# A change to a kernel

A Trainium2 kernel in raw Bass. Each change is traced through the code before it is run; then its result is given, and at the end why.

## The inputs

From the reference program:

~~~python
D_MODEL = 1024
BATCH = 1
SEQ = 512
DEPTH = 2
HEAD_DIM = 64
GM_GROUPS = 4
GM_CHUNK = 128
GM_WIDTH = GM_GROUPS * HEAD_DIM
DA_HEADS = 4
DA_QK_DIM = HEAD_DIM // 2
DA_V_DIM = HEAD_DIM
DA_QK_WIDTH = DA_HEADS * 2 * DA_QK_DIM
DA_WIDTH = DA_HEADS * DA_V_DIM
NSA_HEADS = 8
NSA_KV_GROUPS = 2
NSA_WIDTH = NSA_HEADS * HEAD_DIM
NSA_KV_WIDTH = NSA_KV_GROUPS * HEAD_DIM
CMP_LEN = 32
CMP_STRIDE = 16
CMP_HIDDEN = 256
SLC_LEN = 64
SLC_TOPK = 16
WIN = 512
FORCE_BONUS = 1000.0
Q_BLOCK = 128
SLC_Q_BLOCK = 64
D_FF = 2816
ROPE_THETA = 10000.0
EPS = 1e-6
N_MOD = 9
D_MIX = GM_WIDTH + DA_WIDTH + NSA_WIDTH
IN_WIDTHS = (GM_WIDTH, GM_WIDTH,
             DA_QK_WIDTH, DA_QK_WIDTH, DA_WIDTH,
             NSA_WIDTH, NSA_KV_WIDTH, NSA_KV_WIDTH, NSA_KV_WIDTH,
             NSA_KV_WIDTH, NSA_KV_WIDTH, NSA_KV_WIDTH, 3 * NSA_HEADS)
D_IN = 2 * GM_WIDTH + 2 * DA_QK_WIDTH + DA_WIDTH + NSA_WIDTH + 6 * NSA_KV_WIDTH + 3 * NSA_HEADS
DEPTH_2 = 1
D_MIX_2 = D_MODEL
def setup_inputs(seed=0):
    out = dict(first_inputs(seed))
    for name, value in second_inputs(seed + 1).items():
        if name != "x":
            out[name + "_2"] = value
    return out
def setup_inputs(seed=0):
    import zlib
    import numpy as np
    out = dict(_drawn_inputs(seed))
    spreads = {}
    factors = {'gm_ln_g': 5.217, 'da_lambda': 8.0, 'da_sub_g': 4.984, 'nsa_cmp_pe': 28.253}
    for name, (base, spread) in spreads.items():
        noise = np.random.default_rng([zlib.crc32(name.encode()), seed]).standard_normal(out[name].shape)
        drawn = base * np.exp(spread * noise) if base else spread * noise
        out[name] = __import__('jax').numpy.asarray(drawn.astype(out[name].dtype))
    for name, factor in factors.items():
        out[name] = (out[name] * factor).astype(out[name].dtype)
    return out
~~~

## The kernel

This version passes the check below. Parts that the changes do not touch are left out, as marked.

~~~python
import math
from contextlib import ExitStack
import numpy as np
import concourse.bass as bass
from concourse import mybir
F32 = mybir.dt.float32
U32 = mybir.dt.uint32
F32R = mybir.dt.float32r
BF16 = mybir.dt.bfloat16
ALU = mybir.AluOpType
ACT = mybir.ActivationFunctionType
X = mybir.AxisListType.X
P = 128
# ... lines 14 to 16 left out
KD = D // P
TT = S // P
FF = 2816
KF = FF // P
HD = 64
# ... lines 22 to 28 left out
PH = 8
NSEL = PH * TOP
C_IDENT, C_ONES, C_BLK, C_MASK, C_ROTD, C_ROTN = 0, 128, 256, 384, 512, 640
# ... lines 32 to 39 left out
class Chain:
    def __init__(self, eng, sem, passed=None):
        self.eng, self.sem, self.base, self.n, self.passed = eng, sem, 0, 0, passed
# ... lines 43 to 45 left out
    def add(self, ins):
        ins.then_inc(self.sem, 1)
        self.n += 1
    def wait(self):
        self.eng.wait_ge(self.sem, self.base + self.n)
        if self.passed is not None:
            self.eng.sem_inc(self.passed, 1)
    def clear(self):
        self.eng.sem_clear(self.sem)
# ... lines 55 to 74 left out
        self.before, self.now = None, None
# ... lines 76 to 85 left out
        self.before = self.now
# ... lines 87 to 96 left out
def mod_dot(nc, T, dve, M, row, prod, out, d):
    dve.wait_ge(M["m_dot"], d + 1)
    nc.vector.tensor_tensor_reduce(prod, row, T.crow[:, :], 1.0, 0.0, ALU.mult, ALU.add, out).then_inc(M["m_dot"], 1)
TRIO = 3
GROUP = 4
def first_products(nc, T, wrow, own, xr, hh, hl, v, prod, ps, psD, psE):
    third, fourth, sq, line, acc = own
    M = T.sems.take(nc, "first", "lc_c lc_col lc_silu lc_const lc_x*2 lc_par lc_rest m_pre n_acc m_wide*8 m_row*8 m_dot m_ch m_bg m_line m_flat "
                            "m_turn m_shift n_sq n_sum n_root n_rstd n_xr n_gain n_hi n_v n_lo w_in*6 w_hi w_lo")
    raws = [T.wraw[:, 0], T.wraw[:, 1], third[:, :], fourth[:, :]]
    shift, gain, above = T.mod[:, 0:8], T.gain[:, 0:8], T.mod[:, 8:16]
    wide = [wrow[:, 4 * g:4 * g + 4].rearrange("p a d -> p (a d)").rearrange("p (c n) -> p c n", c=KD) for g in range(2)]
    turned = (ps[:, TRIO], psD[:, 0])
    part = T.eps[:, 13:14]
    with nc.Block() as block:
        @block.sync
        def _(sp):
            def group(g, q):
                sp.dma_start(wide[g][:, 2 * q:2 * q + 2], T.d["adaw"][g, :, 2 * q:2 * q + 2]).then_inc(M["m_wide"][4 * g + q], 16)
            def row(k):
                sp.dma_start(wrow[:, 8 + k], T.d["ada"][0, 4 + k // 2][:, k % 2]).then_inc(M["m_row"][k], 16)
            def weights(n):
# ... lines 119 to 138 stand in the diff
                sp.wait_ge(M["w_lo"], n - 3)
                sp.dma_start(T.wraw[:, n - 4], T.d["wts"][n]).then_inc(M["w_in"][n], 16)
            sp.dma_start(T.par[:, P_LNG:], T.d["par"][0][:, P_LNG:]).then_inc(M["lc_rest"], 16)
            sp.dma_start(T.q1[:, :], T.d["q1"]).then_inc(M["lc_rest"], 16)
            for n in (4, 5):
                sp.wait_ge(M["w_in"][n], 16)
            sp.wait_ge(M["lc_rest"], 32)
        @block.scalar
# ... lines 147 to 154 stand in the diff
                act.wait_ge(M["lc_x"][k // 4], 16)
                if k >= 3:
                    act.wait_ge(M["n_acc"], k - 2)
                nc.scalar.activation(sq[:, k % 2] if k else acc[:, :], T.xT[:, k], ACT.Square).then_inc(M["n_sq"], 1)
# ... lines 159 to 161 left out
            def round_weights(n):
                act.wait_ge(M["w_in"][n], 16)
                nc.scalar.activation(T.whi[:, n], raws[n], ACT.Copy).then_inc(M["w_hi"], 1)
            def high(k):
                act.wait_ge(M["m_shift"], k // GROUP + 1)
# ... lines 167 to 171 left out
                    act.wait_ge(M["n_lo"], k - 1)
                nc.scalar.activation(v[:, k % 2], xr[:, k], ACT.Identity, scale=gain[:, k:k + 1],
                                     bias=shift[:, k:k + 1]).then_inc(M["n_v"], 1)
            for k in range(KD):
# ... lines 176 to 187 stand in the diff
        @block.tensor
        def _(pe):
            def dots(g):
                for c in range(KD):
                    pe.wait_ge(M["m_wide"][4 * g + c // 2], 16)
                    at = 32 * (c % 4)
                    mm = nc.tensor.matmul(psD[at:at + 32, g], T.ccol[:, c:c + 1].to_broadcast([P, 32]), wide[g][:, c],
                                          start=c < 4, stop=c >= 4, skip_group_check=True)
                mm.then_inc(M["m_line"], 1)
            def turn(g):
                pe.wait_ge(M["m_flat"], g + 1)
                for k in range(GROUP):
                    mm = nc.tensor.matmul(turned[g][:, k:k + 1], line[:, g, k * P:(k + 1) * P], part, start=True, stop=True,
                                          skip_group_check=True)
                mm.then_inc(M["m_turn"], 1)
            def trio(k):
                w = slice(k * P, (k + 1) * P)
                pe.wait_ge(M["n_hi"], k + 1)
                for j in range(TRIO):
                    nc.tensor.matmul(ps[:, j], T.whi[:, j, w], hh[:, k], start=k == 0, stop=False)
                    nc.tensor.matmul(ps[:, j], T.wlo[:, j, w], hh[:, k], start=False, stop=False)
                pe.wait_ge(M["n_lo"], k + 1)
# ... lines 210 to 230 stand in the diff
            link.add(nc.vector.memset(T.eps[:, 0:1], EPS))
            link.add(nc.vector.memset(T.eps[:, 1:2], LN_EPS))
            link.add(nc.vector.memset(part, 1.0 / 32))
            link(nc.vector.memset(T.zero[:, :], 0.0))
            def dot(k):
                dve.wait_ge(M["m_row"][k], 16)
                mod_dot(nc, T, dve, M, wrow[:, 8 + k], prod, T.raw[:, KD + k:KD + k + 1], k)
            def moved(g):
                c = slice(GROUP * g, GROUP * g + GROUP)
                dve.wait_ge(M["m_turn"], g + 1)
                nc.vector.tensor_tensor(shift[:, c], turned[g][:, 0:GROUP], T.par[:, P_BADA + GROUP * g:P_BADA + GROUP * g + GROUP],
                                        ALU.add).then_inc(M["m_shift"], 1)
            def slope(k):
                dve.wait_ge(M["m_dot"], k + 2)
                nc.vector.scalar_tensor_tensor(gain[:, k:k + 1], T.raw[:, KD + k:KD + k + 1], T.par[:, P_NG + k:P_NG + k + 1],
                                               above[:, k:k + 1], ALU.mult, ALU.add).then_inc(M["n_gain"], 1)
            def scaled(k):
                nc.vector.tensor_tensor(xr[:, k], T.xT[:, k], T.psN[:, :], ALU.mult).then_inc(M["n_xr"], 1)
            def low(k):
                dve.wait_ge(M["n_v"], k + 1)
                nc.vector.tensor_tensor(hl[:, k], v[:, k % 2], hh[:, k].bitcast(F32), ALU.subtract).then_inc(M["n_lo"], 1)
            def rest(n):
                dve.wait_ge(M["w_hi"], n + 1)
                nc.vector.tensor_tensor(T.wlo[:, n], raws[n], T.whi[:, n].bitcast(F32), ALU.subtract).then_inc(M["w_lo"], 1)
            for k in range(1, KD):
                dve.wait_ge(M["n_sq"], k + 1)
                if k >= 2:
# ... lines 258 to 281 stand in the diff
            rest(3)
    T.sems.leave()
S_SEMS = "w_in*2 w_hi w_lo w_mm "
Q_SEMS = "n_sq n_acc n_sum n_root n_rstd "
class Stream:
    def __init__(self, nc, T, M, first):
        self.nc, self.T, self.M, self.first = nc, T, M, first
    def ahead(self, sp=None, act=None, pool=None, pe=None):
        if sp is not None:
            for j in range(2):
                sp.sem_inc(self.M["w_in"][j], 32)
        if act is not None:
            act.sem_inc(self.M["w_hi"], 3)
        if pool is not None:
            pool.sem_inc(self.M["w_lo"], 5)
        if pe is not None:
            pe.sem_inc(self.M["w_mm"], 4)
    def load(self, sp, i, j):
        sp.wait_ge(self.M["w_lo"], i * 4 + j + 1)
# ... lines 301 to 307 left out
    def rest(self, pool, i, j):
        pool.wait_ge(self.M["w_hi"], i * 4 + j + 1)
        self.nc.gpsimd.tensor_tensor(self.T.wlo[:, j % 4], self.T.wraw[:, j % 2], self.T.whi[:, j % 4].bitcast(F32),
                                     ALU.subtract).then_inc(self.M["w_lo"], 1)
# ... lines 312 to 317 left out
    def slices(self, pe, i, j, out, xh, xl, k0, kt, first, last, x_split):
        pe.wait_ge(self.M["w_lo"], i * 4 + j + 3)
# ... lines 320 to 327 left out
    def pair(self, pe, out, xh, xl, x_hi, x_lo, n=0, done=0, order=range(KD)):
        pe.wait_ge(self.M["w_lo"], n + 4)
# ... lines 330 to 341 left out
def keep_busy(nc, T, pe, out, n, width=S):
    for _ in range(n):
        nc.tensor.matmul(out[:, 0:width], T.const[:, C_IDENT:C_IDENT + P], T.const[:, 0:width], start=True, stop=True,
                         skip_group_check=True)
HALVES = (slice(0, S // 2), slice(S // 2, S))
class Sums:
    def __init__(self, nc, T, M, acc, sq, ps):
        self.nc, self.T, self.M, self.acc, self.sq, self.ps = nc, T, M, acc, sq, ps
# ... lines 350 to 370 left out
            mm = token_sums(self.nc, self.T, self.ps, self.sq[:, (KD - 1) % 2], False, a == 1, range(2 * a, 2 * a + 2))
        mm.then_inc(self.M["n_sum"], 1)
    def root(self, act):
        act.wait_ge(self.M["n_sum"], 1)
# ... lines 375 to 381 stand in the diff
    for t in tiles:
# ... lines 383 to 399 stand in the diff
def norm_split(nc, T, M, u, hi, lo, gain, shift, act=None, dve=None):
    slots = u.shape[1]
    for k in range(KD + 1):
        if act is not None and k < KD:
            act.wait_ge(M["n_u"], k + 1)
            nc.scalar.activation(hi[:, k], u[:, k % slots], ACT.Identity, bias=shift[:, k:k + 1]).then_inc(M["n_hi"], 1)
        if dve is not None:
            if k < KD:
                if slots == 2 and k >= 2:
                    dve.wait_ge(M["n_lo"], k - 1)
                nc.vector.scalar_tensor_tensor(u[:, k % slots], T.xT[:, k], gain[:, k:k + 1], T.psN[:, :],
# ... lines 411 to 421 left out
FFN_SEMS = (N_SEMS + S_SEMS + Q_SEMS + "f_silu f_prod f_ahi f_act f_res f_par f_ch f_lam f_exp f_pre "
            "m_row*3 m_early*2 m_dot m_raw")
LAYER_T = 2 * FFN_T + PROJ_T + OUT_T
def ffn(nc, T, layer, which):
# ... lines 426 to 431 left out
    EARLY = 0 if which else 7
    ahead = which and layer + 1 < L
    col0, dots = (0, 16 * ahead) if which else (16 + 4 * EARLY, 56 - 4 * EARLY)
# ... lines 435 to 437 left out
    with ExitStack() as ctx:
# ... lines 439 to 452 left out
        with ExitStack() as c2:
            psE = c2.enter_context(nc.psum_tensor("m0_psE" + T.tag + str(which), [P, S], F32))
        c3 = ctx.enter_context(ExitStack())
        c3.enter_context(nc.sbuf_tensor("f_hold" + T.tag + str(which), [P, 2 * (KF - KL), S], F32R))
# ... lines 457 to 460 left out
        with ExitStack() as c2:
            c2.enter_context(nc.sbuf_tensor("m0_hold" + T.tag + str(which), [P, KD, S], F32))
# ... lines 463 to 470 left out
        if begun:
            first_products(nc, T, wrow0, own, xr0, hh, hl, sg, a32[:, :, :].rearrange("p a t -> p (a t)"), ps, psD, psE)
        M = T.sems.take(nc, f"ffn{which}", FFN_SEMS)
        W = Stream(nc, T, M, layer * LAYER_T + (FFN_T + PROJ_T + OUT_T if which else 0))
        Q = Sums(nc, T, M, a32[:, 0], sg, T.psN)
        norm = (nc, T, M, sg, hh, hl, gain, shift)
        with nc.Block() as block:
            @block.sync
            def _(sp):
                T.sems.zero_before(sp)
                W.ahead(sp=sp)
                if begun:
                    for j in range(2):
                        sp.sem_inc(M["w_in"][j], 16)
                if EARLY:
                    def early(i, tiles):
                        for j in tiles:
                            W.load(sp, i, j)
                        for g in range(2):
                            sp.wait_ge(M["m_dot"], i * 4 + 2 * g - 1)
# ... lines 491 to 505 left out
                for o in range(KD):
                    while rows < dots // 2 and 2 * rows < sum(split[:o + 1]):
                        if rows < 3:
                            sp.wait_ge(M["w_mm"], UP + 4)
                        else:
                            sp.wait_ge(M["m_dot"], 4 * EARLY + 2 * (rows - 3) + 3)
# ... lines 512 to 520 left out
            def _(pool):
                W.ahead(pool=pool)
                if begun:
                    pool.sem_inc(M["w_lo"], 1)
                    for j in range(3):
                        W.rest(pool, 1, j)
                with pool.Fori(int(begun), KF // 2) as i:
                    W.rest(pool, i, 3)
                    for j in range(3):
                        W.rest(pool, i + 1, j)
                for o in range(KD):
                    for n in range(UP + 3 + 3 * o, UP + 6 + 3 * o):
                        W.rest(pool, n // 4, n % 4)
# ... lines 534 to 536 left out
            def _(act):
                W.ahead(act=act)
                if begun:
                    act.sem_inc(M["w_hi"], 1)
                else:
                    norm_split(*norm, act=act)
                def silu(i, g):
                    act.wait_ge(M["w_mm"], i * 4 + 2 * g + 5)
                    act.wait_ge(M["f_prod"], i * 2 + g + 1)
                    nc.scalar.activation(sg[:, g], ps[:, 2 * g], ACT.Silu).then_inc(M["f_silu"], 1)
# ... lines 547 to 567 left out
            def _(pe):
                W.ahead(pe=pe)
                if begun:
                    pe.sem_inc(M["w_mm"], TRIO)
                else:
                    keep_busy(nc, T, pe, ps[:, 3], 2)
# ... lines 574 to 590 left out
                keep_busy(nc, T, pe, psD[:, 0], 4, P)
                Q.spread(pe)
            @block.vector
            def _(dve):
                dve.sem_inc(M["f_prod"], 2)
                if not begun:
                    norm_split(*norm, dve=dve)
                dve.sem_inc(M["m_dot"], 1)
# ... lines 599 to 606 left out
                if EARLY:
                    with dve.Fori(0, EARLY) as i:
# ... lines 609 to 614 left out
                        dve.wait_ge(M["m_dot"], i * 4 + 5)
# ... lines 616 to 634 left out
                for o in range(KD):
# ... lines 636 to 641 left out
                    if o == 2 and not which:
                        dve.wait_ge(M["f_exp"], 1)
                        link(nc.vector.tensor_tensor(lt[:, 2:3], lt[:, 0:1], lt[:, 1:2], ALU.subtract))
                        link(nc.vector.tensor_tensor(T.lam[:, 0:1], lt[:, 2:3],
                                                     T.const[:, C_LAM + 2 * layer:C_LAM + 2 * layer + 1], ALU.add))
                        link(nc.vector.tensor_tensor(T.lam[:, 1:2], T.par[:, P_SUBG:P_SUBG + 1],
                                                     T.const[:, C_LAM + 2 * layer + 1:C_LAM + 2 * layer + 2], ALU.mult))
                    if o == KD - 1:
                        dve.wait_ge(M["m_dot"], 4 * EARLY + dots + 1)
# ... lines 651 to 665 left out
def proj_mix(nc, T, layer):
    with ExitStack() as ctx:
        M = T.sems.take(nc, "proj_mix", N_SEMS + S_SEMS + "p_rope p_wt p_hi p_lo p_tmm p_tout z_act z_dve "
                                "r_w r_rot r_t1 r_rope r_ch r_var r_root r_tri r_vn r_gelu r_sq r_sg r_y r_sig "
                                "c_w1 c_pe c_zero c_mm1 c_silu c_turn c_hid c_mm2 c_k c_rot")
# ... lines 671 to 707 left out
        with nc.Block() as block:
# ... lines 709 to 729 left out
            def _(pool):
# ... lines 731 to 749 left out
                pool.wait_ge(M["w_lo"], 5 + 3)
# ... lines 751 to 754 left out
                pool.wait_ge(M["w_lo"], 7 + 3)
# ... lines 756 to 764 left out
            def _(act):
# ... lines 766 to 779 left out
                for s in range(ROPE0 + 1, PROJ_T + 1):
# ... lines 781 to 792 left out
                    if s == 11:
                        act.wait_ge(M["c_mm1"], 1)
                        act.wait_ge(M["c_zero"], 5)
                        for kv in range(2):
                            rows = slice(64 * kv, 64 * kv + 2 * NC)
                            nc.scalar.activation(act_rows[rows], hidden[rows], ACT.Silu).then_inc(M["c_silu"], 1)
# ... lines 799 to 890 left out
            def _(dve):
# ... lines 892 to 913 left out
                nc.vector.tensor_copy(T.maskb[:, 0:P], T.const[:, C_IDENT:C_IDENT + P]).then_inc(M["c_zero"], 1)
                nc.vector.tensor_copy(T.maskb[:, P:2 * P], T.const[:, C_MASK:C_MASK + P]).then_inc(M["c_zero"], 1)
# ... lines 916 to 987 left out
def soft_attention(nc, T):
# ... lines 989 to 1008 left out
    with ExitStack() as ctx:
        M = T.sems.take(nc, "soft_attention", "a_s a_nm a_e a_rc a_pr a_ch a_t a_te a_td a_pv a_o "
                                "a_cs a_cm a_ce a_cp a_ct a_cte a_gate b_sq b_sum b_mean b_root b_wide b_mm b_y")
# ... lines 1012 to 1025 left out
        inv = sb("a_inv", [P, 16])
        nlam = sb("a_nlam", [P, 8])
        wide = sb("a_wide", [P, 16, HD])
# ... lines 1029 to 1035 left out
        with nc.Block() as block:
# ... lines 1037 to 1202 left out
            def _(dve):
# ... lines 1204 to 1217 left out
                def weights(g):
                    da, t, i, s = place(g)
                    q = g % SLOTS
                    dve.wait_ge(M["a_e"], 2 * g + 2)
                    if da:
                        n = P * (i + 1)
                        first = 8 * t + 2 * i + s
                        link(nc.vector.reciprocal(rc[:, q, 1:2], sm[:, q, 1:2]))
                        link(nc.vector.tensor_scalar(rc[:, q, 1:2], rc[:, q, 1:2], nlam[:, 0:1],
                                                     den[:, first:first + 1], ALU.mult, ALU.mult))
                        nc.vector.scalar_tensor_tensor(pb[:, q, 0, 0:n], pb[:, q, 1, 0:n], rc[:, q, 1:2],
                                                       pb[:, q, 0, 0:n], ALU.mult, ALU.add).then_inc(M["a_pr"], 1)
                    else:
                        nc.vector.reciprocal(rc[:, q], sm[:, q]).then_inc(M["a_rc"], 1)
# ... lines 1232 to 1268 left out
                def da_mean():
# ... lines 1270 to 1272 left out
                    nc.vector.tensor_tensor(root[:, :], root[:, :], inv[:, :], ALU.mult).then_inc(M["b_mean"], 1)
# ... lines 1274 to 1310 left out
        M = T.sems.take(nc, "out_proj", S_SEMS + Q_SEMS + "x_hi x_lo o_res o_pre")
# ... lines 1312 to 1377 left out
def second_mix(nc, T):
# ... lines 1379 to 1396 left out
    with ExitStack() as ctx:
        M = T.sems.take(nc, "second_mix", S_SEMS + "x_f x_hi x_lo p_wt v_tmm z_act z_dve "
                                "v_w v_pad v_diag v_ch v_conv v_dmm v_dc v_win v_pool v_mu v_cen v_sq v_var v_root v_rcp "
                                "v_nrm v_sc v_y k_c k_s k_sig k_scan k_w k_t k_te k_pv k_o "
                                "o_first o_piv o_low o_res n_acc n_sqa l_part l_mu l_msb l_cen l_cp l_sq l_sum l_var l_pre l_root n_rstd")
# ... lines 1402 to 1447 left out
        with nc.Block() as block:
# ... lines 1449 to 1461 left out
            def _(pe):
# ... lines 1463 to 1474 left out
                def turn(un):
                    hd, t, r, i, cols = place(un)
                    pe.wait_ge(M["k_w"], un + 1)
                    if un >= 2:
                        pe.wait_ge(M["k_te"], un - 1)
                    for k in range(i + 1):
                        mm = nc.tensor.transpose(psT[:, un % 2, k * P:(k + 1) * P],
                                                 take[:, hd % 2, starts[i] + k * P:starts[i] + (k + 1) * P], ident)
                    mm.then_inc(M["k_t"], 1)
# ... lines 1484 to 1580 left out
            def _(act):
# ... lines 1582 to 1663 left out
                for a in range(2):
                    act.wait_ge(M["v_nrm"], a + 1)
                    nc.scalar.activation(h[:, a], h[:, a], ACT.Silu, scale=q1[:, Q_NG + a:Q_NG + a + 1],
# ... lines 1667 to 1683 left out
            def _(pool):
# ... lines 1685 to 1690 left out
                W.rest(pool, 0, 3)
                W.rest(pool, 1, 0)
                for s in range(2, NZ2 + 1):
                    W.rest(pool, (s + 3) // 4, (s + 3) % 4)
# ... lines 1695 to 1706 left out
                for o in range(KD):
                    n = NZ2 + 4 + o
                    if n < MIX_T + 3:
                        W.rest(pool, n // 4, n % 4)
# ... lines 1711 to 1720 left out
            def _(dve):
                link = Chain(dve, M["v_ch"])
                def low(k, n):
                    dve.wait_ge(M["x_hi"], KD + n + 1)
                    nc.vector.tensor_tensor(xl[:, k], y[:, k], xh[:, k].bitcast(F32), ALU.subtract).then_inc(M["x_lo"], 1)
# ... lines 1726 to 1728 left out
                def weigh(un):
# ... lines 1730 to 1733 left out
                    nc.vector.tensor_tensor_scan(c[:, 0:n][:, ::-1], stay[:, hd % 2, cols][:, ::-1], one[:, 0:1].to_broadcast([P, n]),
# ... lines 1735 to 1741 left out
                for k in range(KD + 1):
                    if k < KD:
                        nc.vector.scalar_tensor_tensor(T.xT[:, k], T.xT[:, k], q1[:, Q_FG + k:Q_FG + k + 1],
                                                       T.psN[:, :], ALU.mult, ALU.mult).then_inc(M["x_f"], 1)
# ... lines 1746 to 1750 left out
                nc.vector.tensor_scalar(maskb[:, P:2 * P], T.const[:, C_STRICT:C_STRICT + P], 1.0, -NEG, ALU.subtract,
# ... lines 1752 to 1754 left out
                for s in range(3, NZ2 + 1):
# ... lines 1756 to 1791 left out
                    if s == 11:
# ... lines 1793 to 1795 left out
                        for n, rows, a in parts:
                            inv = T.const[rows, C_INVC + 16 * a:C_INVC + 16 * a + 16]
                            link.add(nc.vector.scalar_tensor_tensor(pooled[rows, a], sums[n][rows, a, PADP:], inv[:, 15:16],
                                                                    pin[rows, a, PADP:], ALU.mult, ALU.subtract))
                            link.add(nc.vector.tensor_tensor(first[rows, a], sums[n][rows, a, PADP:PADP + 16], inv,
# ... lines 1801 to 1823 left out
                for n, k in enumerate(ORDER[:4]):
                    low(k, n)
# ... lines 1826 to 1831 left out
                for n, k in enumerate(ORDER):
                    if n >= 4:
                        low(k, n)
# ... lines 1835 to 1858 left out
                nc.vector.tensor_tensor(acc, acc, T.xT[:, KD - 1], ALU.add).then_inc(M["n_acc"], 1)
                dve.wait_ge(M["l_sum"], 1)
                nc.vector.tensor_copy(mu2, colmu).then_inc(M["l_var"], 1)
                dve.wait_ge(M["l_var"], 1)
# ... lines 1863 to 1869 stand in the diff
        T.sems.leave()
def flat(tile, row, size, at=0):
    whole = tile[:, :, :].rearrange("p m k -> p (m k)")
    at = row * tile.shape[-1] + at
    return whole[:, at:at + size] if isinstance(row, int) else whole[:, bass.ds(at, size)]
def choose_some(nc, T, B, link, n, at):
    a, full = slice(at, at + 8), [P, 8, TOP]
    iota = T.const[:, C_IOTA:C_IOTA + TOP].unsqueeze(1).to_broadcast(full)
# ... lines 1878 to 1881 left out
    for m in range(2):
        link.add(nc.vector.tensor_tensor(eq[:, m], B["partf"][:, m, a].unsqueeze(2).to_broadcast(full), iota,
                                         ALU.is_equal))
    link.wait()
    for m in range(2):
        link.add(nc.vector.tensor_tensor(eq[:, m], eq[:, m], B["ti"][:, m].unsqueeze(1).to_broadcast(full), ALU.mult))
# ... lines 1888 to 1892 left out
def choose_first(nc, T, B, link, dve, M):
    full = [P, TOP, TOP]
    link.add(nc.vector.tensor_tensor(B["cand"].rearrange("p (a b) -> p a b", b=TOP),
                                     T.topv[:, 0].unsqueeze(2).to_broadcast(full),
                                     T.topv[:, 1].unsqueeze(1).to_broadcast(full), ALU.add))
# ... lines 1898 to 1901 left out
    dve.sem_inc(M["h_some"], 1)
    link(nc.vector.match_replace(B["rest"], B["best"][:, 0:8], B["cand"], -3e38))
    link(nc.vector.max(B["best"][:, 8:16], B["rest"]))
    nc.vector.tensor_scalar(B["dif"], B["best"], B["best"][:, 0:1], None, ALU.subtract).then_inc(M["h_dif"], 1)
    link(nc.vector.max_index(B["pos"][:, 8:16], B["best"][:, 8:16], B["rest"]))
    choose_some(nc, T, B, link, 0, 8)
    dve.sem_inc(M["h_some"], 1)
    choose_gates(nc, T, B, link, dve, M, 0)
def choose_gates(nc, T, B, link, dve, M, n):
# ... lines 1911 to 1914 left out
    dve.sem_inc(M["h_pick"], 1)
def choose_best(nc, T, B, link, M, n):
    full = [P, TOP, TOP]
    link.add(nc.vector.tensor_tensor(B["cand"].rearrange("p (a b) -> p a b", b=TOP),
                                     flat(T.topv, 2 * n, TOP).unsqueeze(2).to_broadcast(full),
                                     flat(T.topv, 2 * n + 1, TOP).unsqueeze(1).to_broadcast(full), ALU.add))
# ... lines 1921 to 1923 left out
    link(nc.vector.match_replace(B["rest"], B["best"][:, 0:8], B["cand"], -3e38))
    link(nc.vector.max(B["best"][:, 8:16], B["rest"]))
    link(nc.vector.max_index(B["pos"][:, 8:16], B["best"][:, 8:16], B["rest"]))
    nc.vector.tensor_scalar(B["dif"], B["best"], B["best"][:, 0:1], None, ALU.subtract).then_inc(M["h_dif"], 1)
def choose_pick(nc, T, B, link, dve, M, n):
# ... lines 1929 to 1933 left out
    iota = T.const[:, C_IOTA:C_IOTA + TOP].unsqueeze(1).to_broadcast(full)
    for m in range(2):
        link.add(nc.vector.tensor_tensor(eq[:, m], B["partf"][:, m].unsqueeze(2).to_broadcast(full), iota,
                                         ALU.is_equal))
    link.wait()
    for m in range(2):
        link.add(nc.vector.tensor_tensor(eq[:, m], eq[:, m], B["ti"][:, m].unsqueeze(1).to_broadcast(full),
# ... lines 1941 to 1948 left out
AHEAD = (8, 9, 10, 11, 12)
class Queries(Stream):
    def at(self, n):
        return n % 4 if n < 4 else n % 2
    def raw(self, n):
        if n in AHEAD[0:2]:
            return self.T.kept[:, n - AHEAD[0], 8:16].rearrange("p (a c) m -> p a (c m)", a=4)
        if n == AHEAD[2]:
            return self.T.diag[:, :, 2:4].rearrange("p s k m -> p s (k m)")
        if n == AHEAD[3]:
            return self.T.const[:, C_ONES:C_ONES + D].rearrange("p (a b) -> p a b", a=4)
        if n == AHEAD[4]:
            return self.T.tops[:, :, TT * PH:2 * TT * PH].rearrange("p i m k -> p i (m k)")
        return self.T.wraw[:, n % 2].rearrange("p (a b) -> p a b", a=4)
    def load(self, sp, n):
        src = self.T.d["wts"][self.first + n].rearrange("p (a b) -> p a b", a=self.raw(n).shape[1])
        if n in AHEAD:
            sp.dma_start(self.raw(n), src).then_inc(self.M["w_ahead"][n - AHEAD[0]], 16)
        else:
            sp.wait_ge(self.M["w_lo"], n + 1)
            sp.dma_start(self.raw(n), src).then_inc(self.M["w_in"][n % 2], 16)
    def round(self, act, n):
        if n in AHEAD:
            act.wait_ge(self.M["w_ahead"][n - AHEAD[0]], 16)
        else:
            apart = sum(1 for a in AHEAD if a < n and a % 2 == n % 2)
# ... lines 1975 to 1978 left out
    def rest(self, pool, n):
        pool.wait_ge(self.M["w_hi"], n + 1)
        hi = self.T.whi[:, self.at(n)].rearrange("p (a b) -> p a b", a=self.raw(n).shape[1])
        lo = self.T.wlo[:, self.at(n)].rearrange("p (a b) -> p a b", a=self.raw(n).shape[1])
        self.nc.gpsimd.tensor_tensor(lo, self.raw(n), hi.bitcast(F32), ALU.subtract).then_inc(self.M["w_lo"], 1)
    def part(self, pe, n, out, xh, xl, k0, k1):
        if k0 == 0:
            pe.wait_ge(self.M["w_lo"], n + 3)
# ... lines 1987 to 1990 left out
def peer(nc, T):
    NQ2 = 2 * PH
# ... lines 1993 to 2007 left out
    with ExitStack() as ctx:
        M = T.sems.take(nc, "peer", S_SEMS + f"w_ahead*5 x_t x_n x_hi x_lo e_keys e_q e_q0 e_s0 e_s1 e_sc e_sv e_top e_ch e_x e_xo x_c x_cp g_uv*{LOW + TOPS + OWN + SPARE} "
                                "g_dot g_gelu g_w g_diag g_mm g_ln g_wide g_lnp g_al g_ch g_st g_cp g_rt g_fin g_out g_end h_dif h_exp h_pick h_some")
# ... lines 2011 to 2013 left out
        dot, wgt, diag, aid = T.dot, T.wgt, T.diag, T.aid
        rest, st, mv = T.rest, T.st, T.mv
# ... lines 2016 to 2022 left out
        slots = ([T.low[:, i] for i in range(LOW)] + [T.top[:, i] for i in range(TOPS)]
                 + [T.own[:, i] for i in range(OWN)] + [spare[:, i] for i in range(SPARE)])
        early = [own0 + i for i in range(OWN)] + [2, 4] + [spare0 + i for i in range(SPARE)]
        EARLY = len(early)
# ... lines 2027 to 2039 left out
        banks = ((T.psN[:, :], psF[:, 0]), (psF[:, 1], psF[:, 2]))
        psX = psF[:, 1:3]
        ident = T.const[:, C_IDENT:C_IDENT + P]
        def landed(eng, j):
            eng.wait_ge(M["g_uv"][slot_of[j]], 16 * turn_of[j] + 16)
        with nc.Block() as block:
            @block.sync
            def _(sp):
# ... lines 2048 to 2054 stand in the diff
                sp.wait_ge(M["g_fin"], TT - 1)
                landed(sp, TOTAL - 1)
                for t in range(TT - 1):
                    sp.dma_start(T.d["out"][t], xtok[:, t]).then_inc(M["g_out"], 16)
# ... lines 2059 to 2063 left out
            def _(pool):
# ... lines 2065 to 2067 left out
                def gather(j):
# ... lines 2069 to 2077 left out
                    elif slot_of[j] < own0:
                        pool.wait_ge(M["w_mm"], (4 if j < FIRST else NQ2) + 4)
# ... lines 2080 to 2083 left out
                W.rest(pool, 3)
                W.rest(pool, 4)
                for j in range(OWN):
                    gather(j)
                W.rest(pool, 5)
                for j in range(OWN, EARLY):
                    gather(j)
                W.rest(pool, 6)
                for j in range(EARLY, TOTAL):
                    n, at = divmod(j - EARLY + PAIR, ROWS)
                    if at == 0 and STEP0 + n + 1 < NQ2 and n > 0:
                        W.rest(pool, STEP0 + n + 1)
                    gather(j)
            @block.tensor
            def _(pe):
# ... lines 2099 to 2114 left out
                def turn(n):
                    t, half = divmod(n, 2)
                    pe.wait_ge(M["x_n"], 4 * half + 4)
                    if n >= 2:
                        pe.wait_ge(M["e_xo"], n - 1)
                    for k in range(4):
                        mm = nc.tensor.transpose(psX[:, half, k * P:(k + 1) * P],
                                                 T.xT[:, 4 * half + k, t * P:(t + 1) * P], ident)
                    mm.then_inc(M["e_x"], 1)
# ... lines 2124 to 2127 left out
                def widen(a):
                    pe.wait_ge(M["g_ln"], 16)
                    pe.wait_ge(M["e_q"], NQ2)
                    if a:
                        pe.wait_ge(M["e_sv"], NQ2)
                        pe.wait_ge(M["e_top"], NQ2)
                    for k in range(4):
                        one = T.const[0:8, C_IDENT + 4 * a + k:C_IDENT + 4 * a + k + 1].to_broadcast([8, P])
                        mm = nc.tensor.matmul((psQ, psS)[a][:, k // 2, k % 2 * 256:k % 2 * 256 + 256], one, lnrow, start=True,
                                              stop=True)
                    mm.then_inc(M["g_wide"], 1)
# ... lines 2139 to 2167 left out
                turn(0)
                turn(1)
                for n in range(2, STEP0):
# ... lines 2171 to 2176 left out
                    turn(2 * n - 2)
                    turn(2 * n - 1)
                for n in range(STEP0, NQ2):
# ... lines 2180 to 2195 left out
                scores(NQ2 - 1)
                for s in range(PER * (NQ2 - STEP0), LOOPS):
                    experts(s)
                for a in range(2):
                    widen(a)
# ... lines 2201 to 2208 left out
            def _(act):
# ... lines 2210 to 2228 left out
                def weights(s):
                    j0, size = sets[s]
                    act.wait_ge(M["g_dot"], j0 + size)
                    nc.scalar.activation(dot[:, s % 4, 0:size], dot[:, s % 4, 0:size],
                                         ACT.Gelu_apprx_tanh).then_inc(M["g_gelu"], 1)
                    act.wait_ge(M["g_gelu"], s + 1)
                    act.wait_ge(M["h_pick"], j0 // TOP + 1)
                    for k in range(size):
                        at = j0 % TOP + k
                        nc.scalar.activation(wgt[:, s % 4, k:k + 1], dot[:, s % 4, k:k + 1], ACT.Copy,
                                             scale=T.gates[:, j0 // TOP, at:at + 1]).then_inc(M["g_w"], 1)
                    act.wait_ge(M["g_w"], j0 + size)
                    if s >= 4:
                        act.wait_ge(M["g_mm"], sum(sets[s - 4]))
                    for k in range(size):
                        nc.scalar.activation(diag[:, s % 4, k], ident, ACT.Copy,
                                             scale=wgt[:, s % 4, k:k + 1]).then_inc(M["g_diag"], 1)
# ... lines 2246 to 2275 left out
                weights(0)
                keep(3)
                W.round(act, 6)
                weights(1)
                weights(2)
                exponents(1)
                weights(3)
                keep(4)
                for n in range(STEP0 + 1, NQ2 + 1):
                    s = PER * (n - STEP0)
                    query(n - 1)
                    if n + 1 < NQ2:
                        W.round(act, n + 1)
                    weights(s)
                    weights(s + 1)
                    if n % 2 == 0:
                        keep(n - 1)
                    weights(s + 2)
# ... lines 2294 to 2297 left out
                    for i in range(3, PER):
                        weights(s + i)
                for s in range(PER * (NQ2 - STEP0 + 1), ASETS):
                    weights(s)
                for n in range(FIRST // TOP, GROUPS):
# ... lines 2303 to 2307 left out
                    for s in fours(n):
                        weights(s)
# ... lines 2310 to 2318 left out
            def _(dve):
                link = Chain(dve, M["e_ch"])
                all_kept = scores_kept[:, :, :, :].rearrange("p t n m -> p (t n) m")
                def best(at, sc):
# ... lines 2323 to 2325 left out
                    for i, m in enumerate(at):
                        link.add(nc.vector.match_replace(rest[:, i], T.topv[:, m, 0:8], sc[i], -3e38))
# ... lines 2328 to 2336 left out
                def fresh(n):
                    dve.wait_ge(M["e_sc"], n + 1)
                    best((n, NQ2 + n), [psS[:, n % 2, t * P:(t + 1) * P] for t in range(2)])
                    dve.sem_inc(M["e_top"], 1)
# ... lines 2341 to 2350 left out
                def dots(s):
                    j0, size = sets[s]
                    if j0 == 0:
                        dve.wait_ge(M["e_xo"], 2)
                    if j0 == PH * TOP:
                        dve.wait_ge(M["e_xo"], 2 * TT)
                    if s >= 4:
                        dve.wait_ge(M["g_w"], sum(sets[s - 4]))
                    for k in range(size):
                        j = j0 + k
                        u = slots[slot_of[j]][:, 0:D]
                        landed(dve, j)
                        nc.vector.tensor_tensor_reduce(u, u, xtok[:, j // (PH * TOP)], 1.0, 0.0, ALU.mult, ALU.add,
                                                       dot[:, s % 4, k:k + 1]).then_inc(M["g_dot"], 1)
                def final(t):
# ... lines 2366 to 2379 left out
                    dve.sem_inc(M["g_cp"], 1)
# ... lines 2381 to 2401 left out
                for k in range(KD + 1):
# ... lines 2403 to 2405 left out
                    if k < KD:
# ... lines 2407 to 2412 left out
                        nc.vector.tensor_tensor(tmp[:, k % 2], T.xT[:, k], T.psN[:, :], ALU.mult).then_inc(M["x_t"], 1)
# ... lines 2414 to 2425 left out
                dve.sem_inc(M["e_top"], 2)
# ... lines 2427 to 2458 left out
                def four(n, q, t):
                    dve.wait_ge(M["g_w"], n * TOP + FOUR * (q + 1) - TOP)
                    for k in range(FOUR):
# ... lines 2462 to 2464 left out
                        nc.vector.tensor_tensor_reduce(u, u, xtok[:, t], 1.0, 0.0, ALU.mult, ALU.add,
                                                       dot[:, (LOOPS + q) % 4, k:k + 1]).then_inc(M["g_dot"], 1)
# ... lines 2467 to 2474 left out
                dve.wait_ge(M["e_sv"], NQ2)
# ... lines 2476 to 2491 left out
def build(nc, d):
    T = Tensors()
    T.d = d
    T.sems = Handover()
    with ExitStack() as ctx:
        sb = lambda n, s: ctx.enter_context(nc.sbuf_tensor(n, s, F32))
        T.const = sb("const", [P, C_ALL])
        T.xT = sb("xT", [P, KD, S])
        T.q1 = sb("q1", [P, Q_ALL])
        T.eps = sb("eps", [P, 16])
        T.zero = sb("zero", [P, P])
        with ExitStack() as cw:
# ... lines 2504 to 2509 left out
            T.psN = ctx.enter_context(nc.psum_tensor("psN", [P, S], F32))
# ... lines 2511 to 2545 left out
        T.low = sb("g_low", [P, 5, 2 * D])
        sb("g_hold", [P, 2 * S + TT * D + 4096 + SLOTS_OWN * 2 * D + 2048 + 2048 + 1024 + 3072 + 256 + 128 + small])
        T.top = sb("g_top", [P, 4, 2 * D])
# ... lines 2549 to 2552 left out
        T.crow = s1("crow", [P, D])
        T.par = s1("par", [P, P_ALL])
        T.mod = s1("mod", [P, 80])
        T.gain = s1("gain", [P, 32])
        T.raw = s1("raw", [P, 112])
        T.lam = s1("lam", [P, 16])
        T.ccol = s1("ccol", [P, 64])[:, 0:KD]
# ... lines 2560 to 2579 left out
def constants():
# ... lines 2581 to 2589 left out
    for at, cos, sin, half in ((C_ROTD, C_COSD, C_SIND, 16), (C_ROTN, C_COSN, C_SINN, 32)):
        inv = np.float32(10000.0) ** (-np.arange(half, dtype=np.float32) / np.float32(half))
# ... lines 2592 to 2594 left out
        low = p % (2 * half) < half
# ... lines 2596 to 2703 left out
~~~

## The check

Each version is built for the chip and then run in the instruction-level simulator with its race detector on. The run must end, and the outputs must be finite and agree with the reference within bounds. A version can fail by a data race, a semaphore race, a deadlock, NaN or inf, wrong values, a read of memory that it has not written, or a refusal by the build. The simulator fills memory that was never written with NaN and refuses most reads of bytes that still belong to an earlier tile. The race detector takes semaphore waits and drains, with what follows from them, as order. Queue order serves between TensorE's matmuls and transposes, except in the row-tile case below; on another engine it does not order a compute instruction's write after an earlier compute instruction's read, whatever the distance. It also counts as data races, when nothing orders them, two engines on one PSUM bank and 32-partition quadrant, reads included; two matmuls from different row tiles of one tiling mode into one bank and quadrant; and two Pool instructions in which different Q7 cores both read or both write the same 16 partitions, the cores being counted from each operand's start partition. A wait on an engine's compute instruction covers its earlier compute instructions. Most reads of SBUF or PSUM bytes last written under another tensor's name are refused, padding included.

## Change 1, to the kernel above

~~~diff
--- before.py
+++ after.py
@@ -119,20 +119,23 @@
                 sp.dma_start(raws[n], T.d["wts"][n]).then_inc(M["w_in"][n], 16)
             def x(a):
                 sp.dma_start(T.xT[:, 4 * a:4 * a + 4], T.d["xT"][:, 4 * a:4 * a + 4]).then_inc(M["lc_x"][a], 16)
+            x(0)
             sp.dma_start(T.ccol[:, :], T.d["ccol"]).then_inc(M["lc_col"], 16)
+            sp.dma_start(T.const[:, :], T.d["const"]).then_inc(M["lc_const"], 16)
+            x(1)
             sp.dma_start(T.crow[:, :], T.d["c"]).then_inc(M["lc_c"], 16)
-            sp.dma_start(T.const[:, :], T.d["const"]).then_inc(M["lc_const"], 16)
-            x(0)
-            x(1)
             for q in range(4):
                 group(0, q)
-            for n in range(TRIO):
-                weights(n)
+            weights(0)
+            row(0)
+            weights(1)
             sp.dma_start(T.par[:, 0:P_LNG], T.d["par"][0][:, 0:P_LNG]).then_inc(M["lc_par"], 16)
-            row(0)
+            weights(2)
+            row(1)
+            row(2)
             for q in range(4):
                 group(1, q)
-            for k in range(1, KD):
+            for k in range(3, KD):
                 row(k)
             weights(3)
             for n in (4, 5):
@@ -147,8 +150,6 @@
         def _(act):
             act.wait_ge(M["lc_col"], 16)
             nc.scalar.activation(T.ccol[:, :], T.ccol[:, :], ACT.Silu).then_inc(M["lc_silu"], 1)
-            act.wait_ge(M["lc_c"], 16)
-            nc.scalar.activation(T.crow[:, :], T.crow[:, :], ACT.Silu).then_inc(M["lc_silu"], 1)
             act.wait_ge(M["m_ch"], 4)
             nc.scalar.activation(T.eps[:, 12:13], T.eps[:, 0:1], ACT.Sqrt).then_inc(M["m_pre"], 1)
             def square(k):
@@ -176,12 +177,15 @@
                 square(k)
             act.wait_ge(M["n_sum"], 1)
             nc.scalar.activation(T.root[:, :], T.psN[:, 0:TT], ACT.Sqrt, bias=T.eps[:, 0:1]).then_inc(M["n_root"], 1)
+            act.wait_ge(M["lc_c"], 16)
+            nc.scalar.activation(T.crow[:, :], T.crow[:, :], ACT.Silu).then_inc(M["lc_silu"], 1)
+            round_weights(0)
             flat_line(0)
-            for n in range(TRIO):
+            for n in range(1, TRIO):
                 round_weights(n)
             for k in range(KD):
                 high(k)
-                if k == 2:
+                if k == 3:
                     flat_line(1)
                 if k == 6:
                     round_weights(3)
@@ -210,21 +214,25 @@
                 for j in range(TRIO):
                     nc.tensor.matmul(ps[:, j], T.whi[:, j, w], hl[:, k], start=False, stop=k == KD - 1)
             pe.wait_ge(M["lc_const"], 16)
-            keep_busy(nc, T, pe, psE, 10)
+            keep_busy(nc, T, pe, psE, 5)
             pe.wait_ge(M["n_acc"], KD - 1)
             token_sums(nc, T, T.psN, acc, True, True).then_inc(M["n_sum"], 1)
+            keep_busy(nc, T, pe, psE, 1)
+            spread(nc, T, pe, M["n_rstd"], T.psN).then_inc(M["n_rstd"], 1)
             pe.wait_ge(M["lc_silu"], 1)
             dots(0)
-            spread(nc, T, pe, M["n_rstd"], T.psN).then_inc(M["n_rstd"], 1)
             turn(0)
-            keep_busy(nc, T, pe, psE, 8)
+            keep_busy(nc, T, pe, psE, 2)
+            for n in range(TRIO - 1):
+                pe.wait_ge(M["w_lo"], n + 1)
+                keep_busy(nc, T, pe, psE, 2 - n)
             pe.wait_ge(M["w_lo"], TRIO)
             for k in range(KD):
+                trio(k)
+                if k == 2:
+                    dots(1)
                 if k == 3:
                     turn(1)
-                trio(k)
-                if k == 1:
-                    dots(1)
         @block.vector
         def _(dve):
             link = Chain(dve, M["m_ch"])
@@ -258,24 +266,29 @@
                     dve.wait_ge(M["n_acc"], k - 1)
                 nc.vector.tensor_tensor(acc[:, :], acc[:, :], sq[:, k % 2], ALU.add).then_inc(M["n_acc"], 1)
             dve.wait_ge(M["n_root"], 1)
-            widen(nc, T, dve, M["n_rstd"])
-            dve.wait_ge(M["n_rstd"], 4)
-            for k in range(KD):
+            invert(nc, T, M["n_rstd"])
+            dve.wait_ge(M["lc_silu"], 2)
+            dve.sem_inc(M["m_dot"], 1)
+            dve.wait_ge(M["n_rstd"], 2)
+            for k in range(5):
                 scaled(k)
-                if k >= KD - TRIO:
-                    rest(k - KD + TRIO)
+            dot(0)
+            rest(0)
+            scaled(5)
+            rest(1)
             dve.wait_ge(M["lc_par"], 16)
             nc.vector.scalar_tensor_tensor(above, T.par[:, P_BADA + 8:P_BADA + 16], 1.0, T.par[:, P_NG:P_NG + 8], ALU.add,
                                            ALU.mult).then_inc(M["m_bg"], 1)
             moved(0)
             dve.wait_ge(M["m_bg"], 1)
-            dve.wait_ge(M["lc_silu"], 2)
-            dve.sem_inc(M["m_dot"], 1)
-            for k in range(KD):
+            slope(0)
+            rest(2)
+            for k in range(1, KD):
                 dot(k)
                 slope(k)
-                if k:
-                    low(k - 1)
+                low(k - 1)
+                if k in (1, 2):
+                    scaled(5 + k)
                 if k == 3:
                     moved(1)
             low(KD - 1)
@@ -375,7 +388,7 @@
         self.nc.scalar.activation(self.T.root[:, :], self.ps[:, 0:TT], ACT.Sqrt, bias=self.T.eps[:, 0:1]).then_inc(self.M["n_root"], 1)
     def rstd(self, dve):
         dve.wait_ge(self.M["n_root"], 1)
-        widen(self.nc, self.T, dve, self.M["n_rstd"])
+        invert(self.nc, self.T, self.M["n_rstd"])
     def spread(self, pe):
         spread(self.nc, self.T, pe, self.M["n_rstd"], self.T.psN)
 def token_sums(nc, T, out, x, first, last, tiles=range(TT)):
@@ -383,17 +396,12 @@
         mm = nc.tensor.matmul(out[:, t:t + 1], x[:, t * P:(t + 1) * P], T.const[:, C_ONES:C_ONES + 1],
                               start=first and t == 0, stop=last and t == TT - 1, skip_group_check=True)
     return mm
-def widen(nc, T, dve, sem):
+def invert(nc, T, sem):
     nc.vector.reciprocal(T.inv[:, :], T.root[:, :]).then_inc(sem, 1)
-    dve.wait_ge(sem, 1)
-    wide = T.wide[:, :].rearrange("p (t m) -> p t m", t=TT)
-    for a in range(2):
-        nc.vector.tensor_copy(wide[:, 2 * a:2 * a + 2], T.inv[:, 2 * a:2 * a + 2].unsqueeze(2).to_broadcast([P, 2, P])
-                              ).then_inc(sem, 1)
 def spread(nc, T, pe, sem, out):
+    pe.wait_ge(sem, 1)
     for t in range(TT):
-        pe.wait_ge(sem, t // 2 + 2)
-        mm = nc.tensor.matmul(out[:, t * P:(t + 1) * P], T.wide[:, t * P:(t + 1) * P], T.const[:, C_IDENT:C_IDENT + P],
+        mm = nc.tensor.matmul(out[:, t * P:(t + 1) * P], T.inv[:, t:t + 1].to_broadcast([P, P]), T.const[:, C_IDENT:C_IDENT + P],
                               start=True, stop=True, skip_group_check=True)
     return mm
 N_SEMS = "n_u n_hi n_lo "
@@ -1863,7 +1871,7 @@
                 link(nc.vector.tensor_tensor(mu2, mu2, mu2, ALU.mult))
                 nc.vector.tensor_tensor(T.root[:, :], colsq, mu2, ALU.subtract).then_inc(M["l_var"], 1)
                 dve.wait_ge(M["l_root"], 1)
-                widen(nc, T, dve, M["n_rstd"])
+                invert(nc, T, M["n_rstd"])
                 dve.wait_ge(M["l_msb"], 1)
                 center(0)
                 center(1)
@@ -2048,7 +2056,7 @@
                 T.sems.zero_before(sp)
                 W.ahead(sp=sp)
                 sp.dma_start(keys[:, :, :], T.d["keys"]).then_inc(M["e_keys"], 16)
-                for n in (4, 5) + AHEAD + (6, 7) + tuple(range(AHEAD[-1] + 1, NQ2)):
+                for n in (4,) + AHEAD + (5, 6, 7) + tuple(range(AHEAD[-1] + 1, NQ2)):
                     W.load(sp, n)
                 sp.wait_ge(M["e_sc"], NQ2)
                 sp.dma_start(lnrow, T.d["ln2"]).then_inc(M["g_ln"], 16)
~~~

### Trace

1. The diff, hunk by hunk.
- Hunk 1 (SP): reorders loads; `x(0)` first, `weights`, `row(0..2)` and `lc_par` interleaved; semaphores unchanged.
- Hunk 2 (ACT): removes the early `lc_c` wait and the Silu on `T.crow`.
- Hunk 3 (ACT): puts them after the Sqrt into `T.root`; `round_weights(0)` precedes `flat_line(0)`; `flat_line(1)` moves from k=2 to k=3.
- Hunk 4 (PE): `keep_busy` counts on `psE`; `spread` before `dots(0)`; `w_lo` waits 1, 2; `dots(1)` after `trio(2)`, `turn(1)` after `trio(3)`.
- Hunk 5 (DVE): `invert` for `widen`; `n_rstd` wait 4 becomes 2; `scaled`, `dot`, `rest`, `slope` reordered.
- Hunk 6: `Sums.rstd` calls `invert`.
- Hunk 7: `invert` increments once, with no wait and no copies; `spread` waits for 1 and reads `T.inv` broadcast as `lhsT`.
- Hunk 8: `second_mix` calls `invert`.
- Hunk 9: `peer` load order.

2. Loads in hunk 1. Each row, group, weight and x half has its own semaphore element, and none of the moved DMAs waits, so reordering changes no count. All of rows 0..7, groups 0..7 and weights 0..3 are still issued once.

3. `lc_silu`. Both increments come from ACT: 1 after `ccol`, 2 after `crow`. PE waits for 1 before `dots(0)`, DVE for 2 before `sem_inc(m_dot)`. Can the later Silu close a cycle? It needs `n_sum`, which needs `n_acc` 7 from the DVE adds, all before the DVE wait. No cycle forms.

4. `n_rstd` in `first_products`. Old: reciprocal 1, copies 2 and 3, spread 4, wait 4. New: reciprocal 1, PE `wait_ge(sem, 1)`, spread 2, DVE waits 2. The count agrees. The spread overwrites `T.psN`, which the Sqrt read at columns 0:4: Sqrt, `n_root`, reciprocal, `n_rstd` 1, spread is an unbroken chain.

5. The new operand. `T.inv[:, t:t + 1].to_broadcast([P, P])` as `lhsT` gives out[m, n] = sum over k of inv[k, t] times ident[k, n] = inv[n, t], the same as the old `T.wide` slice. `T.inv` is SBUF, since the old copy read it, and the reciprocal writes it under that name. A zero-step stationary operand has a column step of 0, inside the range that the Trainium skill, "TensorE: Matmul & The Clock Gate", gives for fast weight load, and fp32 does not use that path anyway. The declarations of `T.inv` and `T.wide` are left out.

6. `n_rstd` in the other phases. `Sums.rstd`, `Sums.spread` and `second_mix` share the two helpers. With `widen`, the semaphore reached 3 from DVE; with `invert` it reaches 1. `Sums.spread` as printed adds no `then_inc`. The diff alters only one consumer wait, the 4 to 2 in `first_products`. Is another wait on `n_rstd` left at an old value? None is printed. The readers of `T.psN` in `norm_split`, `x_f` and `x_t` have no printed wait before them, and the blocks that call `Q.spread` end before them. The lines around the spread in `second_mix` are left out.

7. The write-after-read on `T.inv`. PE now reads `T.inv`; the next reciprocal is in a later block. In `first_products` DVE has waited for `n_rstd` 2, after the last spread matmul. The removed `dve.wait_ge(sem, 1)` guarded only the copies. After `invert` in `second_mix` come `dve.wait_ge(l_msb)` and `center`, with no printed read of `T.inv`.

8. `xr` against `wrow`. Rows now land earlier and `scaled(6)`, `scaled(7)` later. `xr0` and `wrow0` are declared in lines left out. Rows write `wrow[:, 8:16]`, groups `wrow[:, 0:8]`; group 1 is read by PE as late as `dots(1)` in both versions while `xr` is live, so `xr` cannot share those bytes.

9. Order of `n_xr`. DVE: `scaled` 0..4, 5, then 6 at k=1 and 7 at k=2. Counts still rise in index order, 1..8. `high(0)` needs `n_xr` 1 and `n_gain` 1; `low(0)` waits `n_v` 1 before `scaled(6)`. A wait for `n_xr` 8 in `high(0)` would deadlock here; those lines of `high` are left out, and the printed ones are per k.

10. Cycle test through ACT, PE, DVE.
- ACT `round_weights(0)` itself waits only for `w_in[0]`. `flat_line(0)` needs `m_line` 1 from `dots(0)`, which follows the spread, reachable by step 4. `turn(0)` waits `m_flat` 1. `moved(0)` waits `m_turn` 1.
- DVE `rest(1)` waits `w_hi` 2, given after `flat_line(0)`; PE gets there without `w_lo`. `rest(2)` comes after `slope(0)`, and PE waits `w_lo` 3 before `trio(0)`.
- k=1: `dot(1)`, `slope(1)` waits `m_dot` 3 (1 + two dots), `low(0)`. k=3: `dot(3)`, `slope(3)` at `m_dot` 5, `low(2)`, then `moved(1)` waits `m_turn` 2.
- PE: `trio(2)` needs `n_lo` 3, given by `low(2)`; `dots(1)`; then `trio(3)`, which contains `pe.wait_ge(M["n_lo"], k + 1)` = 4; only then `turn(1)`.
- `n_lo` 4 comes from `low(3)`, which DVE issues at k=4 as `low(k - 1)`.

11. The k=3 trip on DVE, in order: `dot(3)`, `slope(3)`, `low(2)`, `if k == 3: moved(1)`. `moved(1)` opens with `dve.wait_ge(M["m_turn"], 2)`. `m_turn` has 1 from `turn(0)`; the second increment is in `turn(1)`. In the new PE loop `turn(1)` follows `trio(3)`. `trio(3)` stops at `n_lo` >= 4. At that point `n_lo` is 3 (`low(0)`, `low(1)`, `low(2)`), and `low(3)` stands behind `moved(1)` on the DVE queue. DVE waits for PE and PE waits for DVE.

12. Does the old code avoid this? There `turn(1)` came before `trio(3)`, so `m_turn` reached 2 with `n_lo` at 3. The move removes that. Could another engine raise `n_lo`? The only printed increment is in `low`, and `high` waits on it without adding. In the printed kernel the wait at line 209 stands in the body of `trio` under no `if`, directly before the final matmuls, so the wait is unconditional. The cycle holds on every schedule.

13. PSUM before that point. `turned[1]` is `psD[:, 0]`, never reached. `dots(1)` writes `psD[:, 1]` and ACT reads it after `m_line` 2. `moved(0)` reads `ps[:, 3]` while PE writes `psE`; `psE` is scoped and may alias a bank, by lines left out. The added `keep_busy` after `token_sums` writes `psE` while ACT reads `T.psN`, allocated apart in `build`.

14. Hunk 9. Load 5 waits `w_lo` 6, after the AHEAD loads that wait for nothing; a later phase that is never entered.

15. Weighing. The printed lines show no race or bad read before the `trio` loop, with a small doubt over the aliasing of `psE` and the broadcast operand at build. The `m_turn`/`n_lo` cycle of step 11 is certain and lies in the first block. The forecast is a deadlock at `trio(3)` and `moved(1)`.

Verdict before the run: it deadlocks (chance of passing: 2 in 100).

### Result

The version deadlocked.

~~~text
DeadlockException: Deadlock detected!
simulate(): machine quiescent with 41 timeline(s) still parked — deadlock:
  core 0 I-152: parked on SemWait { wait: SyncWait { sync_type: semaphore, id: 132, ant_name: Some("first_m_shift"), wait_mode: sem_ge_imm, wait_value: Some(2), wait_reg: None }, receive_overhead_ns: 4 }
  core 0 I-282: parked on SemWait { wait: SyncWait { sync_type: semaphore, id: 141, ant_name: Some("first_n_lo"), wait_mode: sem_ge_imm, wait_value: Some(4), wait_reg: None }, receive_overhead_ns: 29 }
  core 0 I-412: parked on SemWait { wait: SyncWait { sync_type: semaphore, id: 131, ant_name: Some("first_m_turn"), wait_mode: sem_ge_imm, wait_value: Some
~~~

## Trying a fix

Step 11 found it. `first_n_lo` at 4 is PE in `trio(3)`, the cut `first_m_turn` line is DVE in `moved(1)`, and `first_m_shift` at 2 is ACT in `high(4)`. `moved(1)` must follow `low(3)`; moving it there keeps the change's later `turn(1)`.

~~~diff
--- before.py
+++ after.py
@@ -290,5 +290,5 @@
                 if k in (1, 2):
                     scaled(5 + k)
-                if k == 3:
+                if k == 4:
                     moved(1)
             low(KD - 1)
~~~

At k=4, `low(3)` brings `n_lo` to 4 before DVE waits for `m_turn` 2, so `trio(3)` and `turn(1)` can finish. `low(3)` needs only `high(3)`, whose `m_shift` count is 1. `high(4)` needs 2, and `low(4)` comes after `moved(1)`. No count changes. The remaining risk is a fault that the deadlock hid: memory sharing in left-out lines, or the earlier AHEAD loads in `peer`. It is moderate. Chance of passing: 77 in 100.

The patched version passed the check.

The run confirms that `moved(1)` after `low(3)` ends the deadlock with the rest of the change kept; no run tested its other hunks alone, and the patched version was not run on a chip. It cures the fault, giving up `moved(1)` ahead of `dot(4)`. "Must follow" is too strong: `turn(1)` before `trio(3)` also breaks the cycle. "Needs only" is false: `low(3)` also stands behind `dot(4)`, which waits for `m_row[4]`, and `slope(4)`.

## Why change 1 failed

The deciding rule comes from the code: a `wait_ge` holds everything behind it on its engine. In the original kernel both waits stood too, but `if k == 3: turn(1)` came before `trio(k)`, so PE passed `turn(1)` before it waited for the fourth `low`.

A chip would hang as well (not run): the Trainium skill, "Debugging Trainium Hangs", names unsatisfiable semaphore waits as a cause of hangs.

The trace in hindsight. Steps 11 and 12 decided it, and both hold: the first found the two waits, the second the protecting order in the old code.

Step 5's reason for SBUF, "since the old copy read it", is unsound, because VectorE reads PSUM too; TensorE cannot, so the pass with that operand is what shows it. Step 6 is wrong that only one consumer wait changes: in `spread` the waits for `t // 2 + 2` also become one wait for 1.

Steps 5, 6, 8, 9 and 13 rested on left-out lines; step 8's "cannot share those bytes" was inferred from the old kernel, and it argues only for group 1: `dots(0)` now reads group 0 after the spread, when `scaled` may already write `xr`. The message settles step 9: ScalarE had reached `high(4)`, so `high(0)` waited for no `n_xr` 8. The patched version keeps the broadcast `T.inv` operand, the `n_rstd` counts, the `psE` writes, the order of the rows, `dots(0)` and `scaled`, and the `peer` load order, and its pass settles those doubts for the build and the simulator.

To carry over. When a change moves a step that increments a semaphore past another step on the same engine, list the waits it now stands behind and find where each increment that they need sits in its own engine's order. If such an increment stands behind a wait that needs the moved step's increment, directly or through further engines, the engines block each other.
